# A change to a kernel

A Trainium2 kernel in Tile for eight cores. Each change is traced through the code before it is run; then its result is given, and at the end why.

## The reference

~~~python
import math
import jax, jax.numpy as jnp
from jax import lax
import numpy as np
D_MODEL = 1024
BATCH = 1
SEQ = 512
DEPTH = 1
LRU_HEADS = 8
LRU_BLOCK = D_MODEL // 8
D_LRU = LRU_HEADS * LRU_BLOCK
CONV_GROUPS = 4
D_CONV = CONV_GROUPS * (D_MODEL // 8)
D_MIX = D_LRU + D_CONV
D_IN = 2 * D_LRU + 3 * D_CONV
IN_SPLITS = (D_LRU, 2 * D_LRU, 2 * D_LRU + D_CONV, 2 * D_LRU + 2 * D_CONV)
LRU_CONV_W = 4
LRU_PADS = ((LRU_CONV_W - 1, 0), (0, LRU_CONV_W - 1))
LRU_C = 8.0
SHORT_CONV_W = 3
PEER_HEADS = 8
PEER_QDIM = 256
PEER_HALF = PEER_QDIM // 2
N_KEYS = 128
N_EXPERTS = N_KEYS * N_KEYS
PEER_TOPK = 16
PEER_CHUNK = 128
LN_EPS = 1e-5
RMS_EPS = 1e-6
ALPHA = (2.0 * DEPTH) ** 0.25
BETA = (8.0 * DEPTH) ** -0.25
kernel_name = "hymba_griffin_shortconv_peer_encoder_block"
def layer_norm(x, g, b):
    xf = x.astype(jnp.float32)
    mu = jnp.mean(xf, axis=-1, keepdims=True)
    var = jnp.mean(jnp.square(xf - mu), axis=-1, keepdims=True)
    y = (xf - mu) * lax.rsqrt(var + LN_EPS) * g.astype(jnp.float32) + b.astype(jnp.float32)
    return y.astype(x.dtype)
def rms_norm(x, g):
    xf = x.astype(jnp.float32)
    y = xf * lax.rsqrt(jnp.mean(jnp.square(xf), axis=-1, keepdims=True) + RMS_EPS) * g.astype(jnp.float32)
    return y.astype(x.dtype)
def depthwise_conv(x, w, pad):
    c = x.shape[-1]
    return lax.conv_general_dilated(
        x, w[:, None, :].astype(x.dtype), window_strides=(1,), padding=[pad],
        dimension_numbers=("NWC", "WIO", "NWC"), feature_group_count=c)
def block_diag_linear(x, w, b):
    bsz, s, d = x.shape
    xh = x.reshape(bsz, s, LRU_HEADS, LRU_BLOCK)
    y = jnp.einsum("bshi,hij->bshj", xh, w.astype(x.dtype)).reshape(bsz, s, d)
    return y + b.astype(x.dtype)
def _linear_recurrence_combine(left, right):
    a_l, b_l = left
    a_r, b_r = right
    return a_l * a_r, a_r * b_l + b_r
def rg_lru(xc, w_a, b_a, w_x, b_x, lam, reverse):
    r = jax.nn.sigmoid(block_diag_linear(xc, w_a, b_a).astype(jnp.float32))
    i = jax.nn.sigmoid(block_diag_linear(xc, w_x, b_x).astype(jnp.float32))
    log_a = -LRU_C * r * jax.nn.softplus(-lam.astype(jnp.float32))
    a = jnp.exp(log_a)
    u = jnp.sqrt(-jnp.expm1(2.0 * log_a)) * (i * xc.astype(jnp.float32))
    if reverse:
        a = jnp.flip(a, axis=1)
        u = jnp.flip(u, axis=1)
    _, h = lax.associative_scan(_linear_recurrence_combine, (a, u), axis=1)
    if reverse:
        h = jnp.flip(h, axis=1)
    return h.astype(xc.dtype)
def peer(x, w_q, k1, k2, u_tab, v_tab):
    bsz, s, d = x.shape
    t = bsz * s
    xt = x.reshape(t, d)
    q = (xt @ w_q.astype(x.dtype)).reshape(t, PEER_HEADS, 2, PEER_HALF)
    s1 = jnp.einsum("thd,kd->thk", q[:, :, 0], k1.astype(x.dtype)).astype(jnp.float32)
    s2 = jnp.einsum("thd,kd->thk", q[:, :, 1], k2.astype(x.dtype)).astype(jnp.float32)
    v1, i1 = lax.top_k(s1, PEER_TOPK)
    v2, i2 = lax.top_k(s2, PEER_TOPK)
    cand_s = (v1[..., :, None] + v2[..., None, :]).reshape(t, PEER_HEADS, PEER_TOPK * PEER_TOPK)
    cand_i = (i1[..., :, None] * N_KEYS + i2[..., None, :]).reshape(t, PEER_HEADS, PEER_TOPK * PEER_TOPK)
    top_s, pos = lax.top_k(cand_s, PEER_TOPK)
    idx = jnp.take_along_axis(cand_i, pos, axis=-1)
    g = jax.nn.softmax(top_s, axis=-1)
    n_blocks = t // PEER_CHUNK
    e_per_tok = PEER_HEADS * PEER_TOPK
    xb_all = xt.reshape(n_blocks, PEER_CHUNK, d)
    ib_all = idx.reshape(n_blocks, PEER_CHUNK, e_per_tok)
    gb_all = g.reshape(n_blocks, PEER_CHUNK, e_per_tok).astype(x.dtype)
    def expert_block(args):
        xb, ib, gb = args
        u = u_tab[ib].astype(x.dtype)
        act = jax.nn.gelu(jnp.einsum("cd,ced->ce", xb, u), approximate=False)
        v = v_tab[ib].astype(x.dtype)
        return jnp.einsum("ce,ced->cd", gb * act, v)
    y = lax.map(expert_block, (xb_all, ib_all, gb_all))
    return y.reshape(bsz, s, d)
def setup_float32(seed: int = 0) -> dict:
    key = jax.random.key(0)
    ks = jax.random.split(key, 28)
    f32 = jnp.float32
    L = DEPTH
    def nrm(k, shape, scale):
        return jax.random.normal(k, shape, f32) * scale
    a0 = jax.random.uniform(ks[10], (L, 2, D_LRU), f32, minval=0.9, maxval=0.999)
    p = a0 ** (1.0 / LRU_C)
    lam = jnp.log(p) - jnp.log1p(-p)
    return {
        "x": nrm(ks[0], (BATCH, SEQ, D_MODEL), 1.0),
        "ln_emb_g": 1.0 + nrm(ks[1], (D_MODEL,), 0.02),
        "ln_emb_b": nrm(ks[2], (D_MODEL,), 0.02),
        "w_in": nrm(ks[3], (L, D_MODEL, D_IN), D_MODEL ** -0.5),
        "lru_conv_w": nrm(ks[4], (L, 2, LRU_CONV_W, D_LRU), LRU_CONV_W ** -0.5),
        "lru_conv_b": nrm(ks[5], (L, 2, D_LRU), 0.01),
        "lru_wa": nrm(ks[6], (L, 2, LRU_HEADS, LRU_BLOCK, LRU_BLOCK), LRU_BLOCK ** -0.5),
        "lru_ba": nrm(ks[7], (L, 2, D_LRU), 0.01),
        "lru_wx": nrm(ks[8], (L, 2, LRU_HEADS, LRU_BLOCK, LRU_BLOCK), LRU_BLOCK ** -0.5),
        "lru_bx": nrm(ks[9], (L, 2, D_LRU), 0.01),
        "lru_lambda": lam,
        "conv_w": nrm(ks[11], (L, SHORT_CONV_W, D_CONV), SHORT_CONV_W ** -0.5),
        "norm_lru_g": 1.0 + nrm(ks[12], (L, D_LRU), 0.02),
        "norm_conv_g": 1.0 + nrm(ks[13], (L, D_CONV), 0.02),
        "w_out": nrm(ks[14], (L, D_MIX, D_MODEL), BETA * D_MIX ** -0.5),
        "ln1_g": 1.0 + nrm(ks[15], (L, D_MODEL), 0.02),
        "ln1_b": nrm(ks[16], (L, D_MODEL), 0.02),
        "peer_wq": nrm(ks[17], (L, D_MODEL, PEER_HEADS * PEER_QDIM), D_MODEL ** -0.5),
        "peer_k1": nrm(ks[18], (L, N_KEYS, PEER_HALF), PEER_HALF ** -0.5),
        "peer_k2": nrm(ks[19], (L, N_KEYS, PEER_HALF), PEER_HALF ** -0.5),
        "peer_u": nrm(ks[20], (L, N_EXPERTS, D_MODEL), D_MODEL ** -0.5),
        "peer_v": nrm(ks[21], (L, N_EXPERTS, D_MODEL), BETA),
        "ln2_g": 1.0 + nrm(ks[22], (L, D_MODEL), 0.02),
        "ln2_b": nrm(ks[23], (L, D_MODEL), 0.02),
    }
def reference_float32(x, ln_emb_g, ln_emb_b, w_in, lru_conv_w, lru_conv_b, lru_wa, lru_ba, lru_wx, lru_bx,
              lru_lambda, conv_w, norm_lru_g, norm_conv_g, w_out, ln1_g, ln1_b,
              peer_wq, peer_k1, peer_k2, peer_u, peer_v, ln2_g, ln2_b):
    h = layer_norm(x, ln_emb_g, ln_emb_b)
    for l in range(DEPTH):
        z = h @ w_in[l].astype(h.dtype)
        xr, gate, cb, cc, cx = jnp.split(z, IN_SPLITS, axis=-1)
        lru = None
        for d, pad in enumerate(LRU_PADS):
            xc = depthwise_conv(xr, lru_conv_w[l, d], pad) + lru_conv_b[l, d].astype(xr.dtype)
            hd = rg_lru(xc, lru_wa[l, d], lru_ba[l, d], lru_wx[l, d], lru_bx[l, d],
                        lru_lambda[l, d], reverse=(d == 1))
            lru = hd if lru is None else lru + hd
        y_lru = jax.nn.gelu(gate) * lru
        y_conv = cb * depthwise_conv(cc * cx, conv_w[l], (1, 1))
        mix = jnp.concatenate([rms_norm(y_lru, norm_lru_g[l]),
                               rms_norm(y_conv, norm_conv_g[l])], axis=-1)
        h = layer_norm(ALPHA * h + mix @ w_out[l].astype(h.dtype), ln1_g[l], ln1_b[l])
        f = peer(h, peer_wq[l], peer_k1[l], peer_k2[l], peer_u[l], peer_v[l])
        h = layer_norm(ALPHA * h + f, ln2_g[l], ln2_b[l])
    return h
_drawn_inputs = setup_float32
def setup_float32(seed=0):
    import zlib
    import numpy as np
    out = dict(_drawn_inputs(seed))
    spreads = {}
    factors = {'lru_ba': 20.279, 'lru_bx': 6.741, 'norm_conv_g': 2.694, 'ln2_g': 7.967, 'ln2_b': 8.217}
    for name, (base, spread) in spreads.items():
        noise = np.random.default_rng([zlib.crc32(name.encode()), seed]).standard_normal(out[name].shape)
        drawn = base * np.exp(spread * noise) if base else spread * noise
        out[name] = __import__('jax').numpy.asarray(drawn.astype(out[name].dtype))
    for name, factor in factors.items():
        out[name] = (out[name] * factor).astype(out[name].dtype)
    return out
def setup_inputs():
    return {k: jnp.asarray(v).astype(jnp.bfloat16) for k, v in setup_float32(0).items()}
def reference(**inputs):
    out = reference_float32(**{k: v.astype(jnp.float32) for k, v in inputs.items()})
    return jax.tree.map(lambda v: v.astype(jnp.bfloat16), out)
~~~

## The kernel

This version passes the check below. Parts that the changes do not touch are left out, as marked.

~~~python
from contextlib import ExitStack
import concourse.bass as bass
import concourse.tile as tile
from concourse import mybir
from concourse.masks import make_identity
AF = mybir.ActivationFunctionType
ALU = mybir.AluOpType
AX = mybir.AxisListType
F32 = mybir.dt.float32
BF = mybir.dt.bfloat16
I32 = mybir.dt.int32
U32 = mybir.dt.uint32
ALPHA = 2.0 ** 0.25
GROUPS = [list(range(8))]
C8 = ("core_a", "core_b", "hbm")
NEG = -3.0e38
def input_shard_spec():
    return {
        "lru_wa": (None, None, C8, None, None),
        "lru_wx": (None, None, C8, None, None),
        "lru_conv_w": (None, None, None, C8),
        "lru_conv_b": (None, None, C8),
# ... lines 23 to 31 left out
def kernel(tc, ins, outs):
    nc = tc.nc
    out = outs[0]
    V, A, P, T = nc.vector, nc.scalar, nc.gpsimd, nc.tensor
    pid = nc.sync.partition_id()
    D = nc.sync.dma_start
    es = ExitStack()
    es.enter_context(tc.manual_schedule())
    P0 = es.enter_context(tc.sbuf_pool(name="p0", bufs=1))
    PS = es.enter_context(tc.psum_pool(name="ps", bufs=2))
    def mm(name):
        return PS.tile([128, 512], F32, name=name, tag="mm", bufs=4)
    def sm(name):
        return PS.tile([128, 512], F32, name=name, tag="sm", bufs=2)
    def tp(name, n=1024):
        return PS.tile([128, n], BF, name=name, tag="tp", bufs=2)
    identf = P0.tile([128, 128], F32, name="identf")
    identb = P0.tile([128, 128], BF, name="identb")
    onesf = P0.tile([128, 128], F32, name="onesf")
    onesb = P0.tile([128, 1], BF, name="onesb")
    mhalf = P0.tile([128, 8], F32, name="mhalf")
    sel64 = P0.tile([128, 64], BF, name="sel64")
    f64 = P0.tile([128, 64], F32, name="f64")
    f32_ = P0.tile([128, 32], F32, name="f32")
    f16 = P0.tile([128, 16], F32, name="f16")
    pair2 = P0.tile([128, 2, 64], F32, name="pair2")
    pair4 = P0.tile([128, 4, 32], F32, name="pair4")
    sel32 = P0.tile([128, 32], BF, name="sel32")
    iotaI = P0.tile([128, 128], I32, name="iotaI")
    iota16 = P0.tile([128, 16], BF, name="iota16")
    hmask = P0.tile([128, 2], BF, name="hmask")
    yr = P0.tile([128, 8, 64], BF, name="yr")
    ycr = P0.tile([64, 8, 64], BF, name="ycr")
    str_ = P0.tile([128, 8, 2], F32, name="str")
    H1T = P0.tile([128, 8, 8, 64], BF, name="H1T")
    UT = P0.tile([128, 16, 8, 128], BF, name="UT")
    h1 = P0.tile([128, 512], F32, name="h1")
    hT = P0.tile([128, 2, 8, 64], BF, name="hT")
    h1c = P0.tile([128, 4, 256], F32, name="h1c")
    g2 = P0.tile([128, 256], BF, name="g2")
    b2 = P0.tile([128, 256], BF, name="b2")
    kk = P0.tile([128, 2, 128], BF, name="kk")
    kT = P0.tile([128, 2, 128], BF, name="kT")
    rq = es.enter_context(tc.sbuf_pool(name="wqp", bufs=1, side="right"))
    wq = rq.tile([128, 8, 2048], BF, name="wq")
    wqf = wq[:].rearrange("p a c -> p (a c)")
    rs = ExitStack()
    W = rs.enter_context(tc.sbuf_pool(name="wp", bufs=1, side="right"))
    g1 = W.tile([128, 512], BF, name="g1")
    b1 = W.tile([128, 512], BF, name="b1")
    wol = W.tile([128, 8, 1024], BF, name="wol")
    woc = W.tile([64, 8, 1024], BF, name="woc")
    hres = W.tile([128, 512], F32, name="hres")
    e1 = ExitStack()
    E = e1.enter_context(tc.sbuf_pool(name="early", bufs=1))
    make_identity(nc, identf[:])
    V.tensor_copy(identb[:], identf[:])
    zt = P0.tile([128, 512], BF, name="zt")
    V.memset(zt[:], 0.0)
    VG = E.tile([16, 128], BF, name="VG")
    VR = E.tile([21, 128], BF, name="VR")
    xt = E.tile([128, 4, 1024], BF, name="xt")
    win = E.tile([128, 8, 448], BF, name="win")
    wiv = ins["w_in"][0].rearrange("(a p) c -> p a c", p=128)
    def x_load(i):
        D(out=xt[:, i, :], in_=ins["x"][0, i * 128:(i + 1) * 128, :])
# ... lines 98 to 111 left out
    D(out=VR[14:16, :], in_=ins["lru_lambda"][0])
    D(out=VR[16:17, :], in_=ins["norm_lru_g"][:, :])
    D(out=VR[17:20, 0:64], in_=ins["conv_w"][0])
    D(out=VR[20:21, 0:64], in_=ins["norm_conv_g"][:, :])
    wa = E.tile([128, 2, 128], BF, name="wa")
    wx = E.tile([128, 2, 128], BF, name="wx")
    D(out=wa[:], in_=ins["lru_wa"][0].rearrange("d h i j -> i (d h) j"))
    D(out=wx[:], in_=ins["lru_wx"][0].rearrange("d h i j -> i (d h) j"))
    D(out=win[:, :, 128:256], in_=wiv[:, :, bass.ds(pid * 128 + 1024, 128)])
    D(out=win[:, :, 384:448], in_=wiv[:, :, bass.ds(pid * 64 + 2048, 64)])
    def bcast(t, ap, q):
        n = 1024 // q
        D(out=t[:], in_=ap.rearrange("(q c) -> q c", q=q).unsqueeze(1).to_broadcast([q, 128 // q, n]))
    un = [UT[:, j].rearrange("p a b -> p (a b)") for j in range(16)]
    def u_load(j):
        D(out=un[j], in_=ins["peer_u"][0, j * 128:(j + 1) * 128, :])
    def u_tile(j, eng):
        ps = tp("ups")
        for dt in range(8):
            T.transpose(ps[:, dt * 128:(dt + 1) * 128], un[j][:, dt * 128:(dt + 1) * 128], identb[:])
        src = ps[:].rearrange("p (a b) -> p a b", a=8)
        if eng is A:
            A.copy(UT[:, j, :, :], src)
        else:
            V.tensor_copy(UT[:, j, :, :], src)
    xo = E.tile([128, 512], BF, name="xo")
    g0 = E.tile([128, 512], BF, name="g0")
    b0 = E.tile([128, 512], BF, name="b0")
    for n in range(2):
        D(out=xo[n * 64:(n + 1) * 64, :], in_=ins["x"][0, bass.ds(pid * 64, 64), n * 512:(n + 1) * 512])
    D(out=kk[:, 0, :], in_=ins["peer_k1"][0])
    D(out=kk[:, 1, :], in_=ins["peer_k2"][0])
    bcast(g0, ins["ln_emb_g"][:], 2)
    bcast(b0, ins["ln_emb_b"][:], 2)
    bcast(g1, ins["ln1_g"][0], 2)
    bcast(b1, ins["ln1_b"][0], 2)
    for j in range(8):
        u_load(j)
    D(out=woc[:], in_=ins["w_out"][0, 1024:1536, :].rearrange("(r p) d -> p r d", p=64))
    for n in range(2):
        D(out=wol[:, n * 4:(n + 1) * 4, :],
          in_=ins["w_out"][0, n * 512:(n + 1) * 512, :].rearrange("(r p) d -> p r d", p=128))
    wqv = ins["peer_wq"][0].rearrange("(a p) c -> p a c", p=128)
    def q_cols(t, dt, n):
        return t[:, dt, :].rearrange("p (g n c) -> p g n c", g=2, n=2)[:, :, n, :]
    def q_load(dt, n):
        D(out=q_cols(wq[:], dt, n), in_=q_cols(wqv, dt, n))
    V.memset(onesf[:], 1.0)
    V.memset(onesb[:], 1.0)
    V.memset(mhalf[:], -0.5)
    P.iota(iotaI[:], [[1, 128]], base=0, channel_multiplier=0)
    P.iota(iota16[:], [[1, 16]], base=0, channel_multiplier=0, allow_small_or_imprecise_dtypes=True)
    P.memset(h1c[:], 0.0)
    warm = P0.tile([128, 2], F32, name="warm")
    V.memset(warm[:], 1.0)
    A.activation(warm[:, 0:1], warm[:, 1:2], AF.Sqrt)
    V.tensor_tensor(f64[:], identf[:, 0:64], identf[:, 64:128], ALU.add)
    V.tensor_tensor(f32_[:], f64[:, 0:32], f64[:, 32:64], ALU.add)
    V.tensor_tensor(f16[:], f32_[:, 0:16], f32_[:, 16:32], ALU.add)
    V.tensor_copy(sel64[:], f64[:])
    V.memset(sel32[:], 0.0)
    V.tensor_copy(sel32[:, 0:16], f16[:])
    V.tensor_scalar(pair2[:], f64[:].unsqueeze(1).to_broadcast([128, 2, 64]), 0.5, None, ALU.mult)
    V.tensor_scalar(pair4[:], f32_[:].unsqueeze(1).to_broadcast([128, 4, 32]), 0.25, None, ALU.mult)
    V.memset(hmask[:], 0.0)
    V.memset(hmask[0:64, 0:1], 1.0)
    V.memset(hmask[64:128, 1:2], 1.0)
    def ln_moments(pool, src, name):
        st = pool.tile([128, 6], F32, name=name + "s")
        V.bn_stats(st[:], src)
        m = pool.tile([128, 2], F32, name=name + "m")
        V.bn_aggr(m[:], st[:])
        V.scalar_tensor_tensor(m[:, 1:2], m[:, 0:1], m[:, 0:1], m[:, 1:2], ALU.mult, ALU.add)
        return m
    def ln_var(pool, m, pair, name):
        ps = sm(name + "p")
        T.matmul(ps[:, 0:2], pair[:].rearrange("p a b -> p (a b)"), m[:], start=True, stop=True)
        r = pool.tile([128, 4], F32, name=name + "r")
        V.tensor_copy(r[:, 0:2], ps[:, 0:2])
        V.scalar_tensor_tensor(r[:, 2:3], r[:, 0:1], r[:, 0:1], r[:, 1:2], ALU.mult, ALU.subtract)
        V.tensor_scalar(r[:, 2:3], r[:, 2:3], -1.0, 1e-5, ALU.mult, ALU.add)
        A.activation(r[:, 2:3], r[:, 2:3], AF.Sqrt)
        return r
    def ln_rstd(r):
        V.reciprocal(r[:, 3:4], r[:, 2:3])
        return r[:, 0:1], r[:, 3:4]
    def ln_finish(pool, m, pair, name):
        return ln_rstd(ln_var(pool, m, pair, name))
    def ln_stats(pool, src, pair, name):
        return ln_finish(pool, ln_moments(pool, src, name), pair, name)
    def busy(n):
        ps = sm("busy")
        for _ in range(n):
            T.matmul(ps[:], identb[:], zt[:], start=True, stop=True)
    busy(2)
    vps = tp("vps")
    T.transpose(vps[:, 0:16], VG[:], identb[0:16, 0:16])
    busy(2)
    GB = E.tile([128, 8, 5], BF, name="GB")
    gb16 = E.tile([128, 8], BF, name="gb16")
    V.memset(GB[:], 0.0)
    V.tensor_scalar(GB[:, :, 2], vps[:, 0:8], -1.0, None, ALU.mult)
    V.tensor_scalar(GB[:, :, 3], vps[:, 0:8], -1.0, None, ALU.mult)
    V.tensor_copy(GB[:, :, 4], vps[:, 8:16])
    V.tensor_copy(gb16[:], vps[:, 0:8])
    ones2 = E.tile([5, 128], BF, name="ones2")
    V.memset(ones2[:], 0.0)
    V.memset(ones2[0:2, :], 1.0)
    wg = E.tile([128, 8, 448], BF, name="wg")
    def wscale(c0, n):
        P.tensor_tensor(wg[:, :, c0:c0 + n], win[:, :, c0:c0 + n],
                        gb16[:].unsqueeze(2).to_broadcast([128, 8, n]), ALU.mult)
    wscale(0, 128)
    wscale(256, 128)
    mv = E.tile([128, 4, 2], F32, name="mv")
    xT = E.tile([128, 8, 512], BF, name="xT")
    for i in range(4):
        ps = tp("xps")
        for dt in range(8):
            T.transpose(ps[:, dt * 128:(dt + 1) * 128], xt[:, i, dt * 128:(dt + 1) * 128], identb[:])
        A.copy(xT[:, :, i * 128:(i + 1) * 128], ps[:].rearrange("p (a b) -> p a b", a=8))
        st = E.tile([128, 2, 6], F32, name="st", bufs=2)
        for s in range(2):
            V.bn_stats(st[:, s, :], xt[:, i, s * 512:(s + 1) * 512])
        V.bn_aggr(mv[:, i, :], st[:])
        if i == 1:
            busy(6)
    ve = E.tile([128, 4], F32, name="ve")
    V.tensor_scalar(ve[:], mv[:, :, 1], 1e-5, None, ALU.add)
    std = E.tile([128, 4], F32, name="std")
    A.activation(std[:], ve[:], AF.Sqrt)
    st5 = E.tile([128, 4, 5], BF, name="st5")
    V.tensor_copy(st5[:, :, 2], mv[:, :, 0])
    V.tensor_tensor(st5[:, :, 3], mv[:, :, 0], st5[:, :, 2], ALU.subtract)
    rstd = E.tile([128, 4], F32, name="rstd")
    V.reciprocal(rstd[:], std[:])
    V.tensor_copy(st5[:, :, 0], rstd[:])
    V.tensor_tensor(st5[:, :, 1], rstd[:], st5[:, :, 0], ALU.subtract)
    V.tensor_copy(st5[:, :, 4], std[:])
    CB = E.tile([5, 448], BF, name="CB")
    rowsb = E.tile([5, 512], BF, name="rowsb")
    Rb = E.tile([128, 512], F32, name="Rb")
    def cproj(c0, n):
        ps = sm("cps")
        for dt in range(8):
            T.matmul(ps[0:5, 0:n], GB[:, dt, :], win[:, dt, c0:c0 + n], start=dt == 0, stop=dt == 7)
        return ps
    def cstore(ps, c0, n):
        A.copy(CB[:, c0:c0 + n], ps[0:5, 0:n])
    def zmore(ps, c0, n, d0, d1=8):
        for dt in range(d0, d1):
            T.matmul(ps[0:n, :], wg[:, dt, c0:c0 + n], xT[:, dt, :], start=dt == 0, stop=False)
    def zbegin(c0, n, name, d1=8):
        ps = mm(name)
        zmore(ps, c0, n, 0, d1)
        return ps
    def zend(ps, c0, n):
        T.matmul(ps[0:n, :], CB[:, c0:c0 + n], rowsb[:], start=False, stop=True)
        return ps
    def col(i, n=128):
        return VC[0:n, i:i + 1]
    cstore(cproj(0, 128), 0, 128)
    vps2 = tp("vps2")
    T.transpose(vps2[:, 0:21], VR[:], identb[0:21, 0:21])
    rps = tp("rps")
    busy(3)
    for i in range(4):
        T.transpose(rps[0:5, i * 128:(i + 1) * 128], st5[:, i, :], identb[:])
    V.tensor_copy(rowsb[:], rps[0:5, 0:512])
    zx = zbegin(0, 128, "zx", 4)
    Rps = mm("Rps")
    T.matmul(Rps[:], ones2[:], rowsb[:], start=True, stop=True)
    zmore(zx, 0, 128, 4)
    zend(zx, 0, 128)
    cps = cproj(128, 320)
    VC = E.tile([128, 21], F32, name="VC")
    V.tensor_copy(VC[:], vps2[:, 0:21])
    hb = E.tile([128, 4], F32, name="hb")
    V.tensor_scalar(hb[:], VC[:, 10:14], 0.5, None, ALU.mult)
    dw = E.tile([128, 8, 128], BF, name="dw")
    spl = E.tile([128, 2], F32, name="spl")
    A.activation(spl[:], VC[:, 14:16], AF.Softplus, scale=-1.0)
    c4 = E.tile([128, 2], F32, name="c4")
    A.copy(Rb[:], Rps[:])
    A.activation(warm[:, 0:1], warm[:, 1:2], AF.Exp)
    cstore(cps, 128, 320)
    for k in range(8):
        V.tensor_scalar(dw[:, k, :], identb[:], col(k), None, ALU.mult)
    col1 = tc.collective(replica_groups=GROUPS, shared_outs=[yr[:], ycr[:], str_[:], H1T[:]], sems=4)
    cc = col1.__enter__()
    sy, sc_, sst, sh = cc.sems
    xrp = E.tile([128, 518], BF, name="xrp")
    P.memset(xrp[:, 0:3], 0.0)
    P.memset(xrp[:, 515:518], 0.0)
    V.tensor_tensor(xrp[:, 3:515], zx[:], Rb[:], ALU.mult)
    V.tensor_scalar(c4[:], spl[:], -4.0, None, ALU.mult)
    zcx = zbegin(256, 128, "zcx", 4)
    R2 = E.tile([64, 512], F32, name="R2")
    P.tensor_tensor(R2[:], Rb[0:64, :], Rb[0:64, :], ALU.mult)
    wscale(128, 128)
    wscale(384, 64)
    scr = win[:].rearrange("p a b -> p (a b)").bitcast(F32)
    zcc = scr[0:64, 0:512]
    pp = scr[0:64, 512:1026]
    cvt = scr[0:64, 1030:1542]
    P.memset(pp[:, 0:1], 0.0)
    P.memset(pp[:, 513:514], 0.0)
    m0 = ln_moments(E, xo[:], "l0")
    xc = E.tile([128, 2, 512], BF, name="xc")
    pcv = []
    for d in range(2):
# ... lines 323 to 326 left out
        pcv.append(ps)
    A.activation(xc[:, 0, :], pcv[0][:], AF.Identity, bias=col(8))
    V.tensor_scalar(xc[:, 1, :], pcv[1][:], col(9), None, ALU.add)
    zmore(zcx, 256, 128, 4)
    zend(zcx, 256, 128)
    th = xt[:].rearrange("p a b -> p (a b)").bitcast(F32).rearrange("p (k t) -> p k t", k=4)
    aa = E.tile([128, 2, 512], F32, name="aa")
    a2 = E.tile([128, 2, 512], F32, name="a2")
    uu = th[:, 2:4, :]
    hh = a2
    pri = []
    for d in range(2):
        ps = mm("ri")
        T.matmul(ps[:], wa[:, d, :], xc[:, d, :], start=True, stop=True)
        A.activation(th[:, d, :], ps[:], AF.Tanh, scale=0.5, bias=hb[:, d:d + 1])
        A.activation(aa[:, d, :], th[:, d, :], AF.Exp, scale=c4[:, d:d + 1], bias=c4[:, d:d + 1])
        if d == 0:
            V.tensor_tensor(zcc, zcx[0:64, :], R2[:], ALU.mult)
            V.tensor_tensor(pp[:, 1:513], zcx[64:128, :], zcc, ALU.mult)
        V.scalar_tensor_tensor(a2[:, d, :], aa[:, d, :], -0.25, aa[:, d, :], ALU.mult, ALU.mult)
        V.tensor_scalar(a2[:, d, :], a2[:, d, :], 0.25, 1e-30, ALU.add, ALU.max)
        ps = mm("ri")
        T.matmul(ps[:], wx[:, d, :], xc[:, d, :], start=True, stop=True)
        pri.append(ps)
    for d in range(2):
        A.activation(th[:, 2 + d, :], pri[d][:], AF.Tanh, scale=0.5, bias=hb[:, 2 + d:3 + d])
    cv2 = E.tile([64, 512], F32, name="cv2")
    P.tensor_scalar(cvt, pp[:, 0:512], col(17, 64), None, ALU.mult)
    for k in (1, 2):
        P.tensor_scalar(cv2[:], pp[:, k:k + 512], col(17 + k, 64), None, ALU.mult)
        P.tensor_tensor(cvt, cvt, cv2[:], ALU.add)
    for d in range(2):
        A.activation(a2[:, d, :], a2[:, d, :], AF.Sqrt)
    r0 = ln_var(E, m0, pair2, "l0")
    zg_ = zend(zbegin(128, 128, "zg"), 128, 128)
    zcb = zend(zbegin(384, 64, "zcb"), 384, 64)
    u_tile(0, A)
    u_tile(1, A)
    zg = E.tile([128, 512], F32, name="zg")
    V.scalar_tensor_tensor(uu[:, 0, :], th[:, 2, :], 1.0, xc[:, 0, :], ALU.add, ALU.mult)
    V.scalar_tensor_tensor(uu[:, 1, :], th[:, 3, :], 1.0, xc[:, 1, :], ALU.add, ALU.mult)
    V.tensor_tensor(uu[:, 0, :], uu[:, 0, :], a2[:, 0, :], ALU.mult)
    V.tensor_tensor_scan(hh[:, 0, :], aa[:, 0, :], uu[:, 0, :], 0.0, ALU.mult, ALU.add)
    V.tensor_tensor(zg[:], zg_[:], Rb[:], ALU.mult)
    gl = zg
    A.activation(gl[:], zg[:], AF.Gelu_apprx_tanh)
    V.tensor_tensor(uu[:, 1, :], uu[:, 1, :], a2[:, 1, :], ALU.mult)
    V.tensor_tensor_scan(hh[:, 1, ::-1], aa[:, 1, ::-1], uu[:, 1, ::-1], 0.0, ALU.mult, ALU.add)
    mu0, rr0 = ln_rstd(r0)
    for j in range(2, 5):
        u_tile(j, A)
    ycs = E.tile([64, 8, 64], BF, name="ycs")
    ycq = E.tile([64, 512], BF, name="ycq")
    yl = E.tile([128, 512], F32, name="yl")
    ys = E.tile([128, 8, 64], BF, name="ys")
    ysq = E.tile([128, 512], BF, name="ysq")
    V.tensor_tensor(yl[:], hh[:, 0, :], hh[:, 1, :], ALU.add)
    V.scalar_tensor_tensor(ys[:].rearrange("p a b -> p (a b)"), yl[:], col(16), gl[:], ALU.mult, ALU.mult)
    inc_y = cc.remote_dma_broadcast_einops(yr[:], ys[:], remote_sem=sy, rearrange="R p S f -> S p R f")
    V.tensor_tensor(zcc, zcb[0:64, :], Rb[0:64, :], ALU.mult)
    V.tensor_tensor(yl[:], yl[:], gl[:], ALU.mult)
    A.activation(ysq[:], yl[:], AF.Square)
    V.scalar_tensor_tensor(ycs[:].rearrange("p a b -> p (a b)"), cvt, col(20, 64), zcc, ALU.mult, ALU.mult)
    inc_c = cc.remote_dma_broadcast_einops(ycr[:], ycs[:], remote_sem=sc_, rearrange="R p S f -> S p R f")
    V.tensor_tensor(cvt, cvt, zcc, ALU.mult)
    A.activation(ycq[:], cvt, AF.Square)
    A.activation(warm[:, 0:1], warm[:, 1:2], AF.Sqrt)
    sps = sm("sps")
    for n in range(2):
        o = sps[n * 64:(n + 1) * 64, :]
        for j in range(8):
            T.matmul(o[:, 2 * j:2 * j + 1], ysq[:, j * 64:(j + 1) * 64], onesb[:], start=True, stop=True)
    for n in range(2):
        o = sps[n * 64:(n + 1) * 64, :]
        for j in range(8):
            T.matmul(o[:, 2 * j + 1:2 * j + 2], ycq[:, j * 64:(j + 1) * 64], onesb[0:64, :], start=True, stop=True)
    sts = E.tile([128, 8, 2], F32, name="sts")
# ... lines 404 to 407 left out
    cc.wait_inc(sst, inc_s, acquire=[str_[:]])
    V.scalar_tensor_tensor(hres[:], xo[:], mu0, g0[:], ALU.subtract, ALU.mult)
    V.scalar_tensor_tensor(hres[:], hres[:], rr0, b0[:], ALU.mult, ALU.add)
    V.tensor_scalar(hres[:], hres[:], ALPHA, None, ALU.mult)
    kps = tp("kps")
    for i in range(2):
# ... lines 414 to 416 left out
    L = es.enter_context(tc.sbuf_pool(name="late", bufs=1, reuse_waits="tile"))
    ACTT = L.tile([128, 16, 512], BF, name="ACTT")
    Gr = L.tile([128, 4, 8, 256], BF, name="Gr")
    VV = L.tile([128, 16, 1024], BF, name="VV")
    iota = L.tile([128, 128, 16], BF, name="iota")
    P.memset(wq[:, 0, 0:1], 0.0)
    for dt in range(8):
        q_load(dt, 0)
    pl = mm("pl")
    pc = mm("pc")
    for r in range(8):
        for n in range(2):
# ... lines 429 to 431 left out
            T.matmul(pl[n * 64:(n + 1) * 64, :], yr[:, r, :], wol[:, r, n * 512:(n + 1) * 512], start=r == 0, stop=r == 7)
    st2 = W.tile([128, 2], F32, name="st2")
    V.tensor_reduce(st2[:], str_[:].rearrange("p r k -> p k r"), AX.X, ALU.add)
    V.tensor_scalar(st2[:, 0:1], st2[:, 0:1], 1.0 / 1024, 1e-6, ALU.mult, ALU.add)
    V.tensor_scalar(st2[:, 1:2], st2[:, 1:2], 1.0 / 512, 1e-6, ALU.mult, ALU.add)
    rms = W.tile([128, 2], F32, name="rms")
    A.activation(st2[:], st2[:], AF.Sqrt)
    V.reciprocal(rms[:], st2[:])
    pre = W.tile([128, 512], F32, name="pre")
    V.scalar_tensor_tensor(pre[:], pc[:], rms[:, 1:2], hres[:], ALU.mult, ALU.add)
    V.scalar_tensor_tensor(pre[:], pl[:], rms[:, 0:1], pre[:], ALU.mult, ALU.add)
    u_tile(5, A)
    u_tile(6, A)
    u_tile(7, A)
    mu, rr = ln_stats(W, pre[:], pair2, "l1")
    busy(2)
    V.scalar_tensor_tensor(h1[:], pre[:], mu, g1[:], ALU.subtract, ALU.mult)
    hi = W.tile([128, 512], BF, name="hi")
    lo = W.tile([128, 512], BF, name="lo")
    V.scalar_tensor_tensor(hi[:], h1[:], rr, b1[:], ALU.mult, ALU.add)
    V.scalar_tensor_tensor(h1[:], h1[:], rr, b1[:], ALU.mult, ALU.add)
    V.tensor_tensor(lo[:], h1[:], hi[:], ALU.subtract)
    for w, src in enumerate((hi, lo)):
# ... lines 455 to 459 left out
        if w == 0:
            busy(4)
            inc = cc.remote_dma_broadcast_einops(H1T[:], hT[:, 0, :, :], remote_sem=sh, repeat="R p a b -> S p R a b")
    P.memset(wq[:, 0, 512:513], 0.0)
    for dt in range(8):
        q_load(dt, 1)
    for j in range(8, 16):
        u_load(j)
    cc.wait_inc(sh, inc, acquire=[H1T[:]])
    col1.__exit__(None, None, None)
    P.iota(iota[:], [[1, 128], [0, 16]], base=0, channel_multiplier=0, allow_small_or_imprecise_dtypes=True)
    def v_load(q):
        D(out=VV[:, q * 2:(q + 1) * 2, :],
          in_=ins["peer_v"][0, q * 256:(q + 1) * 256, :].rearrange("(a p) d -> p a d", p=128))
    for q in range(8):
        v_load(q)
    for q in range(4):
        for ch in range(4):
            o = (q // 2) * 64 + ch * 16
            D(out=h1c[q * 32:q * 32 + 16, ch, :], in_=h1[o:o + 16, (q % 2) * 256:(q % 2) * 256 + 256])
    bcast(g2, ins["ln2_g"][0], 4)
    bcast(b2, ins["ln2_b"][0], 4)
    rs.close()
    M = es.enter_context(tc.sbuf_pool(name="mid", bufs=1, side="right", reuse_waits="tile"))
    Yr = M.tile([128, 4, 1024], BF, name="Yr")
    FIN = M.tile([128, 4, 8, 256], BF, name="FIN")
    qhi = M.tile([128, 1024], BF, name="qhi")
    qlo = M.tile([128, 1024], BF, name="qlo")
    S = M.tile([128, 8, 128], F32, name="S")
    vv = M.tile([128, 8, 16], F32, name="vv")
    ii = M.tile([128, 8, 16], I32, name="ii")
    i_f = M.tile([128, 8, 16], BF, name="i_f")
    cd = M.tile([128, 4, 112], F32, name="cd")
    tv = M.tile([128, 4, 16], F32, name="tv")
    def q_part(qp, b):
        h4, hf = b // 2, b % 2
        for hg in range(2):
            o = ((b % 4) * 2 + hg) * 64
            c = (hg * 4 + h4) * 256 + hf * 128
            for w in range(2):
                for dt in range(8):
                    T.matmul(qp[:, o:o + 64], wq[:, dt, c:c + 128], hT[:, w, dt, :],
                             start=dt == 0 and w == 0, stop=dt == 7 and w == 1)
    def q_split(qp, n):
        s = slice(n * 512, (n + 1) * 512)
        A.copy(qhi[:, s], qp[:])
        V.tensor_tensor(qlo[:, s], qp[:], qhi[:, s], ALU.subtract)
    def scores(n):
        ps = mm("sc")
        for b in range(4):
            o = (n * 4 + b) * 128
            T.matmul(ps[:, b * 128:(b + 1) * 128], qhi[:, o:o + 128], kT[:, b % 2, :], start=True, stop=False)
            T.matmul(ps[:, b * 128:(b + 1) * 128], qlo[:, o:o + 128], kT[:, b % 2, :], start=False, stop=True)
        V.scalar_tensor_tensor(S[:, n * 4:(n + 1) * 4, :].bitcast(I32),
                               ps[:].rearrange("p (a b) -> p a b", a=4).bitcast(I32), -128,
                               iotaI[:].unsqueeze(1).to_broadcast([128, 4, 128]), ALU.bitwise_and, ALU.bitwise_or)
    def topk1(n):
        for b in range(n * 4, n * 4 + 4):
            V.max(vv[:, b, 0:8], S[:, b, :])
            V.match_replace(S[:, b, :], vv[:, b, 0:8], S[:, b, :], NEG)
            V.max(vv[:, b, 8:16], S[:, b, :])
    def topk2(n):
        hs = slice(n * 2, n * 2 + 2)
        v1, v2 = vv[:, n * 4:n * 4 + 4:2, :], vv[:, n * 4 + 1:n * 4 + 4:2, :]
        V.tensor_tensor(cd[:, hs, 0:64].rearrange("p h (a b) -> p h a b", a=4),
                        v1[:, :, 0:4].unsqueeze(3).to_broadcast([128, 2, 4, 16]),
                        v2.unsqueeze(2).to_broadcast([128, 2, 4, 16]), ALU.add)
        V.tensor_tensor(cd[:, hs, 64:112].rearrange("p h (a b) -> p h a b", a=12),
                        v1[:, :, 4:16].unsqueeze(3).to_broadcast([128, 2, 12, 4]),
                        v2[:, :, 0:4].unsqueeze(2).to_broadcast([128, 2, 12, 4]), ALU.add)
        V.scalar_tensor_tensor(cd[:, hs, :].bitcast(I32), cd[:, hs, :].bitcast(I32), -128,
                               iotaI[:, 0:112].unsqueeze(1).to_broadcast([128, 2, 112]),
                               ALU.bitwise_and, ALU.bitwise_or)
        for h in range(n * 2, n * 2 + 2):
            V.max(tv[:, h, 0:8], cd[:, h, :])
            V.match_replace(cd[:, h, :], tv[:, h, 0:8], cd[:, h, :], NEG)
            V.max(tv[:, h, 8:16], cd[:, h, :])
# ... lines 537 to 542 left out
    sems = cc.sems
    def act(j, parts=()):
        ps = mm("ac")
        for dt in range(8):
            T.matmul(ps[:].rearrange("p (r t) -> p r t", r=8), UT[:, j, dt, :], H1T[:, :, dt, :],
                     start=dt == 0, stop=dt == 7)
            if dt % 4 == 3 and len(parts) > dt // 4:
                parts[dt // 4]()
        A.activation(ACTT[:, j, :], ps[:], AF.Gelu)
    scores(0)
    topk1(0)
    topk2(0)
    A.activation(warm[:, 0:1], warm[:, 1:2], AF.Gelu)
    act(0)
    for b in range(4, 8):
        q_part(qp[1], b)
    q_split(qp[1], 1)
    act(1)
    scores(1)
    topk1(1)
    topk2(1)
    for j in range(2, 6):
        act(j)
        u_tile(j + 6, A)
    V.tensor_scalar(ii[:], vv[:].bitcast(I32), 127, None, ALU.bitwise_and)
    V.tensor_copy(i_f[:], ii[:])
    val = M.tile([128, 3, 64], BF, name="val")
    ex = M.tile([128, 4, 16], F32, name="ex")
    V.tensor_tensor(ex[:], tv[:], tv[:, :, 0:1].to_broadcast([128, 4, 16]), ALU.subtract)
    A.activation(ex[:], ex[:], AF.Exp)
    pos_ = M.tile([128, 64], I32, name="pos")
    pos = pos_[:]
    V.tensor_scalar(pos, tv[:].rearrange("p h k -> p (h k)").bitcast(I32), 127, None, ALU.bitwise_and)
    s4 = M.tile([128, 64], I32, name="s4")
    s2_ = M.tile([128, 64], I32, name="s2")
    am = M.tile([128, 64], BF, name="am")
    bm = M.tile([128, 64], I32, name="bm")
    bmf = M.tile([128, 64], BF, name="bmf")
    V.tensor_scalar(s4[:], pos, 4, None, ALU.arith_shift_right)
    V.tensor_scalar(s2_[:], pos, 2, None, ALU.arith_shift_right)
    V.scalar_tensor_tensor(am[:], s2_[:], -12.0, s4[:], ALU.add, ALU.max)
    V.tensor_scalar(bm[:], pos, 64.0, 12.0, ALU.is_lt, ALU.mult)
    V.scalar_tensor_tensor(bm[:], bm[:], 3, pos, ALU.bitwise_or, ALU.bitwise_and)
    V.tensor_copy(bmf[:], bm[:])
    for w, (src, off) in enumerate(((am, 0), (bmf, 1))):
# ... lines 588 to 592 left out
        with nc.allow_low_precision(reason="sum with a single nonzero term, an integer below 128"):
            V.tensor_reduce(val[:, w, :].rearrange("p (h k) -> p h k", h=4), eq, AX.X, ALU.add)
    zz = M.tile([128, 4], F32, name="zz")
    V.tensor_reduce(zz[:], ex[:], AX.X, ALU.add)
    V.reciprocal(zz[:], zz[:])
    V.tensor_tensor(val[:, 2, :].rearrange("p (h k) -> p h k", h=4), ex[:],
                    zz[:].unsqueeze(2).to_broadcast([128, 4, 16]), ALU.mult)
    pad = M.tile([128, 3, 2, 64], BF, name="pad")
    V.tensor_tensor(pad[:], val[:].unsqueeze(2).to_broadcast([128, 3, 2, 64]),
                    hmask[:].unsqueeze(1).unsqueeze(3).to_broadcast([128, 3, 2, 64]), ALU.mult)
    for j in range(6, 10):
        act(j)
        u_tile(j + 6, A)
    ips = sm("ips")
    for q in range(3):
        T.matmul(ips[:, q * 64:(q + 1) * 64], pad[:, q, :, :].rearrange("p a b -> p (a b)"), sel64[:], start=True, stop=True)
    ID = M.tile([128, 3, 64], BF, name="ID")
    V.tensor_copy(ID[:], ips[:, 0:192].rearrange("p (a b) -> p a b", a=3))
    def wqv_(o):
        return wqf[:, o * 2048:(o + 1) * 2048]
    onehot = {}
    def hot(ch):
        o1 = wqv_(ch % 2).rearrange("p (i t) -> p i t", t=16)
        o2 = wqv_(2 + ch % 2).rearrange("p (i t) -> p i t", t=16)
        ts = slice(ch * 16, (ch + 1) * 16)
        def bc(q):
            return ID[:, q, ts].unsqueeze(1).to_broadcast([128, 128, 16])
        V.tensor_tensor(o1, iota[:], bc(0), ALU.is_equal)
        V.tensor_tensor(o2, iota[:], bc(1), ALU.is_equal)
        V.tensor_tensor(o1, o1, bc(2), ALU.mult)
        onehot[ch] = (o1, o2)
    def gate_part(ch, t4):
        def run():
            o1, o2 = onehot[ch]
            gs = wqv_(4 + ch % 2).rearrange("p (c i t) -> p c i t", c=8, i=16)
            ps = sm("gp")
            for t in range(4):
                tt = t4 * 4 + t
                T.matmul(ps[:, t * 128:(t + 1) * 128], o2[:, :, tt], o1[:, :, tt], start=True, stop=True)
            A.copy(gs[:, :, :, t4 * 4:t4 * 4 + 4].rearrange("p c i t -> p t (c i)"),
                   ps[:].rearrange("p (t c) -> p t c", t=4))
        return run
    def gsend(ch):
        gs = wqv_(4 + ch % 2).rearrange("p (c f) -> p c f", c=8)
        return cc.remote_dma_broadcast_einops(Gr[:, ch, :, :], gs, remote_sem=sems[ch], rearrange="R p S f -> S p R f")
    def gwait(ch, inc):
        cc.wait_inc(sems[ch], inc, acquire=[Gr[:, ch, :, :]])
    gas = {}
    def gact(ch, half):
        if half == 0:
            gas[ch] = wqv_(6 + ch % 2).rearrange("p (j r t) -> p j r t", j=16, r=8)
        js = slice(half * 8, half * 8 + 8)
        V.tensor_tensor(gas[ch][:, js], Gr[:, ch, :, :].rearrange("p r (j t) -> p j r t", j=16)[:, js],
                        ACTT[:].rearrange("p j (r t) -> p j r t", r=8)[:, js, :, ch * 16:(ch + 1) * 16], ALU.mult)
    hot(0)
    hot(1)
    act(10)
    act(11)
    act(12, [gate_part(0, 0), gate_part(0, 1)])
    act(13, [gate_part(0, 2), gate_part(0, 3)])
    gi = [gsend(0)]
    hot(2)
    act(14, [gate_part(1, 0), gate_part(1, 1)])
    act(15, [gate_part(1, 2), gate_part(1, 3)])
    gi.append(gsend(1))
    gwait(0, gi[0])
    hot(3)
    gact(0, 0)
    gact(0, 1)
    A.activation(warm[:, 0:1], warm[:, 1:2], AF.Sqrt)
    fin_inc = {}
    def vpart(ch, py, j0, j1):
        ga = gas[ch]
        for j in range(j0, j1):
            for n in range(2):
                T.matmul(py[n][:], ga[:, j, :, :].rearrange("p r t -> p (r t)"), VV[:, j, n * 512:(n + 1) * 512],
                         start=j == 0, stop=j == 15)
    def vsend(ch, py):
        yo = wqv_(ch % 2)[:, 0:1024]
        A.copy(yo[:, 0:512], py[0][:])
        V.tensor_copy(yo[:, 512:1024], py[1][:])
        return cc.remote_dma_broadcast_einops(Yr[:, ch, :], yo, remote_sem=sems[4 + ch],
                                              rearrange="R (S p) f -> S (R p) f")
    x2t = {}
    def ln2a(ch):
        pf = sm("pf")
        for q in range(4):
            T.matmul(pf[q * 32:(q + 1) * 32, 0:256], sel32[:], Yr[:, ch, q * 256:(q + 1) * 256], start=True, stop=True)
        x2 = M.tile([128, 256], F32, name="x2", bufs=2)
        V.scalar_tensor_tensor(x2[:], h1c[:, ch, :], ALPHA, pf[:, 0:256], ALU.mult, ALU.add)
        x2t[ch] = (x2, ln_moments(M, x2[:], f"l2{ch}"))
    def ln2b(ch):
        x2, m = x2t[ch]
        mu, rr = ln_finish(M, m, pair4, f"l2{ch}")
        V.scalar_tensor_tensor(x2[:], x2[:], mu, g2[:], ALU.subtract, ALU.mult)
        fo = M.tile([128, 256], BF, name="fo", bufs=2)
        V.scalar_tensor_tensor(fo[:], x2[:], rr, b2[:], ALU.mult, ALU.add)
        fin_inc[ch] = cc.remote_dma_broadcast_einops(FIN[:, ch, :, :], fo[:], remote_sem=sems[8 + ch],
                                                     repeat="R p f -> S p R f")
    ov = out[0].rearrange("(r c t) (q d) -> c q t r d", r=8, c=4, q=4)
    def store(ch):
        cc.wait_inc(sems[8 + ch], fin_inc[ch], acquire=[FIN[:, ch, :, :]])
        for q in range(4):
            D(out=ov[ch, q], in_=FIN[q * 32:q * 32 + 16, ch, :, :])
    for ch in range(4):
        py = [mm("y0"), mm("y1")]
# ... lines 699 to 730 left out
~~~

## The check

Each version is built for the chip and then run in the instruction-level simulator with its race detector on. The run must end, and the outputs must be finite and agree with the reference within bounds. A version can fail by a data race, a semaphore race, a deadlock, NaN or inf, wrong values, a read of memory that it has not written, or a refusal by the build. The simulator fills memory that was never written with NaN and refuses most reads of bytes that still belong to an earlier tile. Tile gives a tile its slot at its first write; tiles of one tag take their slots in the order in which the code first writes them, while other ready work may be reordered; a deadlock over slots is found when the kernel is built.

## Change 1, to the kernel above

~~~diff
--- before.py
+++ after.py
@@ -139,14 +139,12 @@
     b0 = E.tile([128, 512], BF, name="b0")
     for n in range(2):
         D(out=xo[n * 64:(n + 1) * 64, :], in_=ins["x"][0, bass.ds(pid * 64, 64), n * 512:(n + 1) * 512])
+    bcast(g0, ins["ln_emb_g"][:], 2)
+    bcast(b0, ins["ln_emb_b"][:], 2)
+    for j in range(8):
+        u_load(j)
     D(out=kk[:, 0, :], in_=ins["peer_k1"][0])
     D(out=kk[:, 1, :], in_=ins["peer_k2"][0])
-    bcast(g0, ins["ln_emb_g"][:], 2)
-    bcast(b0, ins["ln_emb_b"][:], 2)
-    bcast(g1, ins["ln1_g"][0], 2)
-    bcast(b1, ins["ln1_b"][0], 2)
-    for j in range(8):
-        u_load(j)
     D(out=woc[:], in_=ins["w_out"][0, 1024:1536, :].rearrange("(r p) d -> p r d", p=64))
     for n in range(2):
         D(out=wol[:, n * 4:(n + 1) * 4, :],
@@ -162,6 +160,9 @@
     P.iota(iotaI[:], [[1, 128]], base=0, channel_multiplier=0)
     P.iota(iota16[:], [[1, 16]], base=0, channel_multiplier=0, allow_small_or_imprecise_dtypes=True)
     P.memset(h1c[:], 0.0)
+    eps = P0.tile([128, 2], F32, name="eps")
+    V.memset(eps[:, 0:1], 1e-5)
+    V.memset(eps[:, 1:2], 1e-6)
     warm = P0.tile([128, 2], F32, name="warm")
     V.memset(warm[:], 1.0)
     A.activation(warm[:, 0:1], warm[:, 1:2], AF.Sqrt)
@@ -189,8 +190,7 @@
         r = pool.tile([128, 4], F32, name=name + "r")
         V.tensor_copy(r[:, 0:2], ps[:, 0:2])
         V.scalar_tensor_tensor(r[:, 2:3], r[:, 0:1], r[:, 0:1], r[:, 1:2], ALU.mult, ALU.subtract)
-        V.tensor_scalar(r[:, 2:3], r[:, 2:3], -1.0, 1e-5, ALU.mult, ALU.add)
-        A.activation(r[:, 2:3], r[:, 2:3], AF.Sqrt)
+        A.activation(r[:, 2:3], r[:, 2:3], AF.Sqrt, scale=-1.0, bias=eps[:, 0:1])
         return r
     def ln_rstd(r):
         V.reciprocal(r[:, 3:4], r[:, 2:3])
@@ -236,10 +236,8 @@
         V.bn_aggr(mv[:, i, :], st[:])
         if i == 1:
             busy(6)
-    ve = E.tile([128, 4], F32, name="ve")
-    V.tensor_scalar(ve[:], mv[:, :, 1], 1e-5, None, ALU.add)
     std = E.tile([128, 4], F32, name="std")
-    A.activation(std[:], ve[:], AF.Sqrt)
+    A.activation(std[:], mv[:, :, 1], AF.Sqrt, bias=eps[:, 0:1])
     st5 = E.tile([128, 4, 5], BF, name="st5")
     V.tensor_copy(st5[:, :, 2], mv[:, :, 0])
     V.tensor_tensor(st5[:, :, 3], mv[:, :, 0], st5[:, :, 2], ALU.subtract)
@@ -271,19 +269,21 @@
     def col(i, n=128):
         return VC[0:n, i:i + 1]
     cstore(cproj(0, 128), 0, 128)
+    cps = cproj(256, 128)
+    busy(3)
     vps2 = tp("vps2")
     T.transpose(vps2[:, 0:21], VR[:], identb[0:21, 0:21])
     rps = tp("rps")
-    busy(3)
+    busy(2)
     for i in range(4):
         T.transpose(rps[0:5, i * 128:(i + 1) * 128], st5[:, i, :], identb[:])
     V.tensor_copy(rowsb[:], rps[0:5, 0:512])
     zx = zbegin(0, 128, "zx", 4)
+    cstore(cps, 256, 128)
     Rps = mm("Rps")
     T.matmul(Rps[:], ones2[:], rowsb[:], start=True, stop=True)
     zmore(zx, 0, 128, 4)
     zend(zx, 0, 128)
-    cps = cproj(128, 320)
     VC = E.tile([128, 21], F32, name="VC")
     V.tensor_copy(VC[:], vps2[:, 0:21])
     hb = E.tile([128, 4], F32, name="hb")
@@ -294,7 +294,6 @@
     c4 = E.tile([128, 2], F32, name="c4")
     A.copy(Rb[:], Rps[:])
     A.activation(warm[:, 0:1], warm[:, 1:2], AF.Exp)
-    cstore(cps, 128, 320)
     for k in range(8):
         V.tensor_scalar(dw[:, k, :], identb[:], col(k), None, ALU.mult)
     col1 = tc.collective(replica_groups=GROUPS, shared_outs=[yr[:], ycr[:], str_[:], H1T[:]], sems=4)
@@ -327,8 +326,6 @@
         pcv.append(ps)
     A.activation(xc[:, 0, :], pcv[0][:], AF.Identity, bias=col(8))
     V.tensor_scalar(xc[:, 1, :], pcv[1][:], col(9), None, ALU.add)
-    zmore(zcx, 256, 128, 4)
-    zend(zcx, 256, 128)
     th = xt[:].rearrange("p a b -> p (a b)").bitcast(F32).rearrange("p (k t) -> p k t", k=4)
     aa = E.tile([128, 2, 512], F32, name="aa")
     a2 = E.tile([128, 2, 512], F32, name="a2")
@@ -340,14 +337,17 @@
         T.matmul(ps[:], wa[:, d, :], xc[:, d, :], start=True, stop=True)
         A.activation(th[:, d, :], ps[:], AF.Tanh, scale=0.5, bias=hb[:, d:d + 1])
         A.activation(aa[:, d, :], th[:, d, :], AF.Exp, scale=c4[:, d:d + 1], bias=c4[:, d:d + 1])
-        if d == 0:
+        V.scalar_tensor_tensor(a2[:, d, :], aa[:, d, :], -0.25, aa[:, d, :], ALU.mult, ALU.mult)
+        V.tensor_scalar(a2[:, d, :], a2[:, d, :], 0.25, 1e-30, ALU.add, ALU.max)
+        if d == 1:
             V.tensor_tensor(zcc, zcx[0:64, :], R2[:], ALU.mult)
             V.tensor_tensor(pp[:, 1:513], zcx[64:128, :], zcc, ALU.mult)
-        V.scalar_tensor_tensor(a2[:, d, :], aa[:, d, :], -0.25, aa[:, d, :], ALU.mult, ALU.mult)
-        V.tensor_scalar(a2[:, d, :], a2[:, d, :], 0.25, 1e-30, ALU.add, ALU.max)
         ps = mm("ri")
         T.matmul(ps[:], wx[:, d, :], xc[:, d, :], start=True, stop=True)
         pri.append(ps)
+        if d == 0:
+            zmore(zcx, 256, 128, 4)
+            zend(zcx, 256, 128)
     for d in range(2):
         A.activation(th[:, 2 + d, :], pri[d][:], AF.Tanh, scale=0.5, bias=hb[:, 2 + d:3 + d])
     cv2 = E.tile([64, 512], F32, name="cv2")
@@ -358,10 +358,13 @@
     for d in range(2):
         A.activation(a2[:, d, :], a2[:, d, :], AF.Sqrt)
     r0 = ln_var(E, m0, pair2, "l0")
+    cpg = cproj(128, 128)
+    cstore(cpg, 128, 128)
+    cpb = cproj(384, 64)
+    cstore(cpb, 384, 64)
     zg_ = zend(zbegin(128, 128, "zg"), 128, 128)
     zcb = zend(zbegin(384, 64, "zcb"), 384, 64)
     u_tile(0, A)
-    u_tile(1, A)
     zg = E.tile([128, 512], F32, name="zg")
     V.scalar_tensor_tensor(uu[:, 0, :], th[:, 2, :], 1.0, xc[:, 0, :], ALU.add, ALU.mult)
     V.scalar_tensor_tensor(uu[:, 1, :], th[:, 3, :], 1.0, xc[:, 1, :], ALU.add, ALU.mult)
@@ -373,8 +376,9 @@
     V.tensor_tensor(uu[:, 1, :], uu[:, 1, :], a2[:, 1, :], ALU.mult)
     V.tensor_tensor_scan(hh[:, 1, ::-1], aa[:, 1, ::-1], uu[:, 1, ::-1], 0.0, ALU.mult, ALU.add)
     mu0, rr0 = ln_rstd(r0)
-    for j in range(2, 5):
+    for j in range(1, 5):
         u_tile(j, A)
+    busy(3)
     ycs = E.tile([64, 8, 64], BF, name="ycs")
     ycq = E.tile([64, 512], BF, name="ycq")
     yl = E.tile([128, 512], F32, name="yl")
@@ -396,6 +400,8 @@
         o = sps[n * 64:(n + 1) * 64, :]
         for j in range(8):
             T.matmul(o[:, 2 * j:2 * j + 1], ysq[:, j * 64:(j + 1) * 64], onesb[:], start=True, stop=True)
+    u_tile(5, A)
+    busy(2)
     for n in range(2):
         o = sps[n * 64:(n + 1) * 64, :]
         for j in range(8):
@@ -419,9 +425,19 @@
     Gr = L.tile([128, 4, 8, 256], BF, name="Gr")
     VV = L.tile([128, 16, 1024], BF, name="VV")
     iota = L.tile([128, 128, 16], BF, name="iota")
-    P.memset(wq[:, 0, 0:1], 0.0)
+    P.memset(un[8][:, 0:1], 0.0)
+    for j in range(8, 12):
+        u_load(j)
+    bcast(g1, ins["ln1_g"][0], 2)
+    bcast(b1, ins["ln1_b"][0], 2)
     for dt in range(8):
         q_load(dt, 0)
+    for dt in range(8):
+        q_load(dt, 1)
+    for j in range(12, 16):
+        u_load(j)
+    u_tile(6, V)
+    busy(2)
     pl = mm("pl")
     pc = mm("pc")
     for r in range(8):
@@ -432,19 +448,20 @@
             T.matmul(pl[n * 64:(n + 1) * 64, :], yr[:, r, :], wol[:, r, n * 512:(n + 1) * 512], start=r == 0, stop=r == 7)
     st2 = W.tile([128, 2], F32, name="st2")
     V.tensor_reduce(st2[:], str_[:].rearrange("p r k -> p k r"), AX.X, ALU.add)
-    V.tensor_scalar(st2[:, 0:1], st2[:, 0:1], 1.0 / 1024, 1e-6, ALU.mult, ALU.add)
-    V.tensor_scalar(st2[:, 1:2], st2[:, 1:2], 1.0 / 512, 1e-6, ALU.mult, ALU.add)
+    A.activation(st2[:, 0:1], st2[:, 0:1], AF.Sqrt, scale=1.0 / 1024, bias=eps[:, 1:2])
+    A.activation(st2[:, 1:2], st2[:, 1:2], AF.Sqrt, scale=1.0 / 512, bias=eps[:, 1:2])
     rms = W.tile([128, 2], F32, name="rms")
-    A.activation(st2[:], st2[:], AF.Sqrt)
     V.reciprocal(rms[:], st2[:])
     pre = W.tile([128, 512], F32, name="pre")
     V.scalar_tensor_tensor(pre[:], pc[:], rms[:, 1:2], hres[:], ALU.mult, ALU.add)
     V.scalar_tensor_tensor(pre[:], pl[:], rms[:, 0:1], pre[:], ALU.mult, ALU.add)
-    u_tile(5, A)
-    u_tile(6, A)
     u_tile(7, A)
-    mu, rr = ln_stats(W, pre[:], pair2, "l1")
-    busy(2)
+    u_tile(8, A)
+    r1 = ln_var(W, ln_moments(W, pre[:], "l1"), pair2, "l1")
+    for j in range(9, 12):
+        u_tile(j, A)
+    busy(3)
+    mu, rr = ln_rstd(r1)
     V.scalar_tensor_tensor(h1[:], pre[:], mu, g1[:], ALU.subtract, ALU.mult)
     hi = W.tile([128, 512], BF, name="hi")
     lo = W.tile([128, 512], BF, name="lo")
@@ -460,11 +477,6 @@
         if w == 0:
             busy(4)
             inc = cc.remote_dma_broadcast_einops(H1T[:], hT[:, 0, :, :], remote_sem=sh, repeat="R p a b -> S p R a b")
-    P.memset(wq[:, 0, 512:513], 0.0)
-    for dt in range(8):
-        q_load(dt, 1)
-    for j in range(8, 16):
-        u_load(j)
     cc.wait_inc(sh, inc, acquire=[H1T[:]])
     col1.__exit__(None, None, None)
     P.iota(iota[:], [[1, 128], [0, 16]], base=0, channel_multiplier=0, allow_small_or_imprecise_dtypes=True)
@@ -563,7 +575,7 @@
     topk2(1)
     for j in range(2, 6):
         act(j)
-        u_tile(j + 6, A)
+        u_tile(j + 10, A)
     V.tensor_scalar(ii[:], vv[:].bitcast(I32), 127, None, ALU.bitwise_and)
     V.tensor_copy(i_f[:], ii[:])
     val = M.tile([128, 3, 64], BF, name="val")
@@ -600,9 +612,8 @@
     pad = M.tile([128, 3, 2, 64], BF, name="pad")
     V.tensor_tensor(pad[:], val[:].unsqueeze(2).to_broadcast([128, 3, 2, 64]),
                     hmask[:].unsqueeze(1).unsqueeze(3).to_broadcast([128, 3, 2, 64]), ALU.mult)
-    for j in range(6, 10):
-        act(j)
-        u_tile(j + 6, A)
+    act(6)
+    act(7)
     ips = sm("ips")
     for q in range(3):
         T.matmul(ips[:, q * 64:(q + 1) * 64], pad[:, q, :, :].rearrange("p a b -> p (a b)"), sel64[:], start=True, stop=True)
@@ -646,18 +657,20 @@
                         ACTT[:].rearrange("p j (r t) -> p j r t", r=8)[:, js, :, ch * 16:(ch + 1) * 16], ALU.mult)
     hot(0)
     hot(1)
-    act(10)
-    act(11)
-    act(12, [gate_part(0, 0), gate_part(0, 1)])
-    act(13, [gate_part(0, 2), gate_part(0, 3)])
+    act(8)
+    act(9)
+    act(10, [gate_part(0, 0), gate_part(0, 1)])
+    act(11, [gate_part(0, 2), gate_part(0, 3)])
     gi = [gsend(0)]
     hot(2)
-    act(14, [gate_part(1, 0), gate_part(1, 1)])
-    act(15, [gate_part(1, 2), gate_part(1, 3)])
+    act(12, [gate_part(1, 0), gate_part(1, 1)])
+    act(13, [gate_part(1, 2), gate_part(1, 3)])
     gi.append(gsend(1))
     gwait(0, gi[0])
+    gact(0, 0)
     hot(3)
-    gact(0, 0)
+    act(14)
+    act(15)
     gact(0, 1)
     A.activation(warm[:, 0:1], warm[:, 1:2], AF.Sqrt)
     fin_inc = {}
~~~

### Trace

1. Hunks, in the diff's order.
 - Loads: `kk` now loads after `u_load(0..7)`; the `g1`/`b1` loads leave this place.
 - New `eps` [128,2] F32 in P0, with two V memsets.
 - `ln_var` folds -1 and 1e-5 into the Sqrt ACTIVATE.
 - `ve` goes; Sqrt reads `mv[:, :, 1]`.
 - `cproj(128, 320)` is split: `cproj(256, 128)` early (tag "sm"), with `busy(3)` and `busy(2)` around `vps2`; its `cstore` sits after `zbegin`.
 - The old `cstore(cps, 128, 320)` goes.
 - `zmore`/`zend` of `zcx` (tag "mm") move behind the `d == 0` "wx" matmul; the V reads of `zcx` move to `d == 1`.
 - `cproj(128,128)` and `cproj(384,64)` with their `cstore` now stand after `r0`; `u_tile(1)` shifts.
 - `busy(3)`, `u_tile(5)` and `busy(2)` are added near `sps`.
 - `un[8]` memset, u loads 8 to 15, `g1`/`b1`, and both halves of `q_load` are placed at pool L.
 - The RMS scale folds into two Sqrt ACTIVATEs; `u_tile` 7 to 11 surround `r1`.
 - `u_tile(j + 10)`, the act order and `gact(0, 0)` move.

2. `eps`: does anything read it before it is written? `V.memset(eps[:, 0:1], 1e-5)` and the 1e-6 memset precede every use in the code, and the dependency tracking orders them for A. A [128,1] SBUF pointer as bias is legal for ACTIVATE (the Trainium skill, ScalarE page). In `ln_var`, -1·(mu²-m2)+1e-5 equals the removed arithmetic. For RMS, scale 1/1024 and 1/512 with bias 1e-6 match the removed lines. Size is 8 bytes per partition. Closed.

3. `g1`, `b1`: the load now follows `P.memset(un[8][:, 0:1], 0.0)`; the first read is `V.scalar_tensor_tensor(h1[:], pre[:], mu, g1[:], ...)`, later in the code. `kk` is read only from the `kps` part on, whose body is partly left out. Both reads come after their loads.

4. Tag "sm", bufs=2: `cproj(0,128)` takes one slot, `cps` the other, `busy(3)` reuses the first after `cstore(…, 0, 128)`. Can `busy(2)` stick while `cps` is live? The slot of `busy(3)` frees once its three matmuls end. Even if the slot of `cps` were needed, its release hangs on `cstore(cps, 256, 128)` on ACT, which needs only the eight matmuls of `cps` that already ran and earlier ACT work. No cycle follows from the data dependencies.

5. Tag "mm", bufs=4: `zx`, `Rps`, `zcx`, pcv0, pcv1, then wa0, wx0. The body that makes `pcv` is left out, though two tiles are read. At wx0 the live tiles are `zcx`, wa0, and possibly a pcv, whose reads (`xc`) are already in the code. From a free pool a slot exists. Under strict rotation wx0 would land on the slot of `zcx`, whose remaining matmuls are written after wx0; this is the one place where slot order could matter. The allocator is described as using a free pool, so this stays a possibility only.

6. The split `cproj`: which bytes does the late call read? `T.matmul(ps[0:5, 0:n], GB[:, dt, :], win[:, dt, c0:c0 + n], ...)` reads all 128 partitions of `win`, columns 128:256 and 384:448 for every dt. Between the old place and the new one stands `scr = win[:].rearrange("p a b -> p (a b)").bitcast(F32)`, with `zcc = scr[0:64, 0:512]`, `pp = scr[0:64, 512:1026]`, `cvt = scr[0:64, 1030:1542]`. So `win` is scratch from there on.

7. Index check. A `win` row is 8·448 = 3584 bf16 = 1792 fp32.
 - dt=0, columns 128:256: bf16 128..255, fp32 64..127, inside `zcc`.
 - dt=1: bf16 576..703, fp32 288..351, `zcc`.
 - dt=2: bf16 1024..1151, fp32 512..575, `pp`.
 - dt=4: bf16 1920..2047, fp32 960..1023, `pp`.
 - dt=6: bf16 2816..2943, fp32 1408..1471, `cvt`.
 - dt=7: bf16 3264..3391, fp32 1632..1695, untouched.
 For dt=0..6, then, partitions 0 to 63 of the gate columns are overwritten.

8. Are the writes ahead of the late reads? `V.tensor_tensor(zcc, zcx[0:64, :], R2[:], ALU.mult)` and `V.tensor_tensor(pp[:, 1:513], ...)` run at `d == 1`; `P.tensor_scalar(cvt, pp[:, 0:512], ...)` follows. All stand before `cpg = cproj(128, 128)`. They are views of the same tile, so the tracked order makes the matmul wait for them: no race, but new contents. `wscale(128, 128)` and `wscale(384, 64)` still read `win` before the overwrite, so `wg` is good; only `CB` suffers.

9. What values result? Each fp32 of `zcc`, `pp` and `cvt` is read as two bf16. The low half is 16 mantissa bits of a full fp32 product, in effect arbitrary; its exponent field is all ones about once in 256. Per bf16 column pair, the low halves are every even column. A gate column of this parity contracts 64 partitions × 7 dt = 448 such words, so most of the 64 even gate columns meet at least one inf or NaN. Rows 0 and 1 of `GB` are zero there (`V.memset(GB[:], 0.0)`), but 0·inf is NaN also. Other low halves are finite yet reach magnitudes near 1e38.

10. Onward: `cstore(cpg, 128, 128)` copies the NaN into `CB[:, 128:256]`; `zend(zbegin(128, 128, "zg"), ...)` contracts it with `rowsb`, so whole rows of `zg_` are NaN, then `gl`, `ys`, `yr` and every core. `cpb` (columns 384:448; dt=0 gives fp32 192..223 in `zcc`) goes the same way. The early `cproj(256, 128)` precedes `scr` and is sound.

11. Remaining places. `sps` takes one "sm" slot and `busy(2)` the other; a matmul start in another bank does not clear the bits of `sps`. The u tiles: loads 8..15 precede `u_tile` 8..11 and 12..15, and `act(8..15)` follows them. `gact(0, 0)` needs `ACTT` 0..7, done; `gact(0, 1)` follows `act(15)`. `hot(3)` rewrites slices 1 and 3 after the gate parts of chunk 1. None adds a fault.

12. Weighing: the late `cproj` over a `win` already reused as fp32 scratch is certain on every schedule, since tracked dependencies enforce it. Arbitrary low halves read as bf16 make NaN or inf in `CB` all but sure, before any comparison of finite values. The slot question of step 5 is only possible. The forecast is NaN or inf on the way, with plain wrong values as the lesser alternative.

Verdict before the run: it produces NaN or inf (chance of passing: 3 in 100).

### Result

The version produced NaN or inf.

~~~text
concourse.bass_interp.WorkerFailure: Worker process crashed during simulation: 1 (exit code 1), 2 (exit code 1), 3 (exit code 1), 4 (exit code 1), 5 (exit code 1), 6 (exit code 1), 7 (exit code 1), 8 (exit code 1)
Worker 1 raised bass_rust.NonfiniteError: win_156 has 19 nan elements, 0.115966796875%
(The other workers' errors are in this exception's `raised`, and on stderr.)
~~~

## Why change 1 failed

Another version passed the same check. Against the failing version:

~~~diff
--- before.py
+++ after.py
@@ -309,10 +309,9 @@
     P.tensor_tensor(R2[:], Rb[0:64, :], Rb[0:64, :], ALU.mult)
     wscale(128, 128)
     wscale(384, 64)
-    scr = win[:].rearrange("p a b -> p (a b)").bitcast(F32)
-    zcc = scr[0:64, 0:512]
-    pp = scr[0:64, 512:1026]
-    cvt = scr[0:64, 1030:1542]
+    zcc = E.tile([64, 512], F32, name="zcc")[:]
+    pp = E.tile([64, 514], F32, name="pp")[:]
+    cvt = E.tile([64, 512], F32, name="cvt")[:]
     P.memset(pp[:, 0:1], 0.0)
     P.memset(pp[:, 513:514], 0.0)
     m0 = ln_moments(E, xo[:], "l0")
~~~

The message reports NaN in `win_156`: 19 elements at 0.115966796875% is 19 of 16384, that is 128×128, the shape of one `win[:, dt, c0:c0 + n]` operand with n=128. `cproj(0, 128)` and `cproj(256, 128)` run before the scratch writes, and `cpb` reads only 64 columns, so of the printed reads only `cpg = cproj(128, 128)` fits. The message names no instruction or dt.

The order decides it. `scr` is an fp32 view of `win`; `zcc`, `pp` and `cvt` are written on partitions 0 to 63, and only afterwards does the moved `cproj` read columns 128:256 as bf16. For dt=0 these are fp32 64 to 127 of `zcc`. The low halves make 64×64 = 4096 arbitrary words; at one all-ones exponent in 256, about 16 are expected, close to 19. In the starting kernel `cproj(128, 320)` read `win` before the first scratch write.

The rule comes from the code: a tile reused through a view no longer holds its weights where it was written through that view.

The repair gives `zcc`, `pp` and `cvt` tiles of their own, so `win` stays intact: a cure. The finiteness check only spoke first. On a chip (not run) the same ordered writes replace the weights, so `CB` would be wrong and the gate with it: the printed code shows harm there too.

The trace in hindsight. Steps 6 to 8 decided it: the late `cproj` reads `win` after `scr` is written, and dependencies order it so. Recounted, the seven ranges of dt=0 to 6 fall in the scratch, dt=7 does not, and 448 words per even column stands, except in column 128: there dt=2 reads fp32 512, the zeroed `pp[:, 0:1]`, which leaves 384. Step 9 overlooked that one column, without effect on its verdict; The run stopped earlier than step 10 follows it: at the `win` operand, before `CB`.

The passing version keeps the slot use of steps 4 and 5 and the moves of step 11, so those doubts are settled for the build and the simulator. Step 5 rested partly on the left-out `pcv` body; step 9's odds were an estimate, which 19 against 16 supports.

To carry over. When a change moves a read of a tile later, look for views of that tile (`bitcast`, `rearrange`) written as scratch between the old place and the new one, and compare the index ranges.
